# A change to a kernel

A Trainium2 kernel in raw Bass. Each change is traced through the code before it is run; then its result is given, and at the end why.

## The inputs

From the reference program:

~~~python
D_MODEL = 1024
BATCH = 1
SEQ = 128
DEPTH = 2
DEC_BATCH = 1
DEC_SEQ = 256
PAST_LEN = 128
GRID_W = 64
FN_WIDTH = D_MODEL // 4
FN_GROUPS = 4
FN_GROUP_DIM = FN_WIDTH // FN_GROUPS
DA_WIDTH = D_MODEL // 2
DA_HEADS = 4
DA_VDIM = DA_WIDTH // DA_HEADS
DA_HALF = DA_VDIM // 2
HG_WIDTH = D_MODEL // 4
HG_HEADS = 4
HG_DK = HG_WIDTH // HG_HEADS
HG_DV = HG_WIDTH // HG_HEADS
MIX_WIDTH = FN_WIDTH + DA_WIDTH + HG_WIDTH
PROJ_WIDTH = FN_WIDTH + 3 * DA_WIDTH + 5 * HG_WIDTH
CHUNK = 64
Q_BLOCK = 128
ROPE_THETA = 10000.0
N_EXPERTS = 64
TOP_K = 8
N_GROUPS = 8
TOPK_GROUPS = 4
D_EXPERT = 128
D_SHARED = 128
ROUTED_SCALE = 2.5
EPS = 1e-6
kernel_name = "hybrid_fnet_diffattn_hgrn2_moe_dit_step"
_drawn_inputs = setup_inputs
def setup_inputs(seed: int = 0) -> dict:
    key = jax.random.key(seed)
    ks = jax.random.split(key, 26)
    def nrm(k, shape, s):
        return jax.random.normal(k, shape, jnp.float32) * s
    return {
        'x_prompt': nrm(ks[0], (BATCH, SEQ, D_MODEL), 1.0),
        'x_sample': nrm(ks[1], (DEC_BATCH, DEC_SEQ, D_MODEL), 1.0),
        'cache_k': nrm(ks[2], (DEC_BATCH, DEPTH, PAST_LEN, DA_HEADS, 2 * DA_HALF), 1.0),
        'cache_v': nrm(ks[3], (DEC_BATCH, DEPTH, PAST_LEN, DA_HEADS, DA_VDIM), 1.0),
        'state_hgrn': nrm(ks[4], (DEC_BATCH, DEPTH, 2, HG_HEADS, HG_DK, HG_DV), 0.5),
        'c': nrm(ks[5], (DEC_BATCH, D_MODEL), 1.0),
        'c_ctx': nrm(ks[6], (D_MODEL,), 1.0),
        'w_ada': nrm(ks[7], (DEPTH, D_MODEL, 6 * D_MODEL), 0.5 * D_MODEL ** -0.5),
        'b_ada': nrm(ks[8], (DEPTH, 6 * D_MODEL), 0.02),
        'norm_g': 1.0 + nrm(ks[9], (DEPTH, 2, D_MODEL), 0.02),
        'w_in': nrm(ks[10], (DEPTH, D_MODEL, PROJ_WIDTH), D_MODEL ** -0.5),
        'w_fourier': nrm(ks[11], (DEPTH, FN_WIDTH, FN_WIDTH), FN_WIDTH ** -0.5),
        'lambdas': nrm(ks[12], (DEPTH, 4, DA_HALF), 0.1),
        'attn_norm_g': 1.0 + nrm(ks[13], (DEPTH, DA_VDIM), 0.02),
        'lower_bounds': nrm(ks[14], (DEPTH, 2, HG_WIDTH), 1.0),
        'hg_norm_g': 1.0 + nrm(ks[15], (DEPTH, HG_DV), 0.02),
        'w_out': nrm(ks[16], (DEPTH, MIX_WIDTH, D_MODEL), MIX_WIDTH ** -0.5),
        'w_router': nrm(ks[17], (DEPTH, D_MODEL, N_EXPERTS), D_MODEL ** -0.5),
        'router_bias': nrm(ks[18], (DEPTH, N_EXPERTS), 0.01),
        'w_gate': nrm(ks[19], (DEPTH, N_EXPERTS, D_MODEL, D_EXPERT), D_MODEL ** -0.5),
        'w_up': nrm(ks[20], (DEPTH, N_EXPERTS, D_MODEL, D_EXPERT), D_MODEL ** -0.5),
        'w_down': nrm(ks[21], (DEPTH, N_EXPERTS, D_EXPERT, D_MODEL), D_EXPERT ** -0.5),
        'ws_gate': nrm(ks[22], (DEPTH, D_MODEL, D_SHARED), D_MODEL ** -0.5),
        'ws_up': nrm(ks[23], (DEPTH, D_MODEL, D_SHARED), D_MODEL ** -0.5),
        'ws_down': nrm(ks[24], (DEPTH, D_SHARED, D_MODEL), D_SHARED ** -0.5),
        'final_g': 1.0 + nrm(ks[25], (D_MODEL,), 0.02),
    }
def setup_inputs(seed=0):
    import zlib
    import numpy as np
    out = dict(_drawn_inputs(seed))
    spreads = {}
    factors = {'state_hgrn': 5.483, 'hg_norm_g': 2.892, 'final_g': 2.779}
    for name, (base, spread) in spreads.items():
        noise = np.random.default_rng([zlib.crc32(name.encode()), seed]).standard_normal(out[name].shape)
        drawn = base * np.exp(spread * noise) if base else spread * noise
        out[name] = jnp.asarray(drawn.astype(out[name].dtype))
    for name, factor in factors.items():
        out[name] = (out[name] * factor).astype(out[name].dtype)
    return out
~~~

## The kernel

This version passes the check below. Parts that the changes do not touch are left out, as marked.

~~~python
from contextlib import ExitStack
import concourse.bass as bass
from concourse import mybir
F32 = mybir.dt.float32
F32R = mybir.dt.float32r
U8 = mybir.dt.uint8
I32 = mybir.dt.int32
U32 = mybir.dt.uint32
ALU = mybir.AluOpType
ACT = mybir.ActivationFunctionType
AX = mybir.AxisListType
P = 128
# ... lines 13 to 36 left out
    out, at = {}, 0
# ... lines 38 to 41 left out
class Signal:
    def __init__(self, sem, start=0, layer=1):
        self.sem, self.start, self.layer = sem, start, layer
    def at(self, l, n):
        return self.start + l * self.layer + n
class InOrder:
    def __init__(self, eng, sem):
        self.eng, self.sem, self.n = eng, sem, 0
    def after(self, ins):
        self.n += 1
        ins.then_inc(self.sem, 1)
        self.eng.wait_ge(self.sem, self.n)
class Banks:
    def __init__(self, banks, full, empty, depth):
        self.banks, self.full_sem, self.empty_sem = banks, full, empty
# ... lines 57 to 60 left out
    def plan(self, phase, stage, n, bank=None, each=1):
# ... lines 62 to 66 left out
    def plan_one(self, phase, stage, i, bank, each=1):
# ... lines 68 to 71 left out
    def _at(self, stage, i, more, phase=None):
# ... lines 73 to 75 left out
    def bank_of(self, stage, i=0):
        return self.banks[self.uses[self.phase][stage, i][0]]
    def claim(self, pe, stage, i=0, more=0):
        b, v = self._at(stage, i, more)
        pe.wait_ge(self.empty_sem[b], v + 1)
        return self.banks[b]
    def filled(self, ins, stage, i=0):
        ins.then_inc(self.full_sem[self.uses[self.phase][stage, i][0]], 1)
    def read(self, eng, stage, i=0, more=0, phase=None):
        b, v = self._at(stage, i, more + 1, phase)
        eng.wait_ge(self.full_sem[b], v)
        return self.banks[b]
    def emptied(self, ins, stage, i=0):
        ins.then_inc(self.empty_sem[self.uses[self.phase][stage, i][0]], 1)
    def wait_emptied(self, eng, stage, i=0, more=0):
        b, v = self._at(stage, i, more + 1)
        eng.wait_ge(self.empty_sem[b], v + 1)
def trunk_program(nc, T, CF, CM, y_prompt, y_sample, new_k, new_v, new_state):
    DEPTH, _, _, DH, VD = T["cache_k"].shape[1], 0, 0, T["cache_k"].shape[3], T["cache_k"].shape[4]
    D = T["x_prompt"].shape[2]
    NJ = D // P
    NTILE = (T["x_prompt"].shape[1] + T["x_sample"].shape[1]) // P
    TOK = NTILE * P
    SPAN = (slice(0, P), slice(P, TOK))
    DK = VD // 2
    HH, HK = T["state_hgrn"].shape[3], T["state_hgrn"].shape[4]
    HW = HH * HK
    DA = DH * VD
    FN = T["w_fourier"].shape[1]
    E = T["w_router"].shape[2]
# ... lines 106 to 108 left out
    PROJ = T["w_in"].shape[2]
    KEYS = TOK + T["cache_k"].shape[2]
    SCALE = DK ** -0.5
# ... lines 112 to 114 left out
    with ctx:
        def sb(name, shape, dt=F32):
            return ctx.enter_context(nc.sbuf_tensor(name, shape, dt))
        def sem(name):
            return ctx.enter_context(nc.semaphore(name))
# ... lines 120 to 147 left out
        mixT = big[:, :].rearrange("p (j t) -> p j t", j=NJ)
# ... lines 149 to 171 left out
        eps_t = sb("eps_t", [P, 1])
        cond = sb("cond", [P, 2, NJ])
        scond = sb("scond", [P, NJ, 2])
        mod = sb("mod", [P, 6, NJ, 2])
        gain = sb("gain", [P, NJ, 2])
        mod_rows = sb("mod_rows", [P, 2, D])
# ... lines 178 to 185 stand in the diff
        w_four = mixer(2, FN)
        w_router = sb("w_router", [P, NJ, E])
        cache_k = mixer(DA)
        cache_v = mixer(DA)
        state0 = sb("state0", [P, 4, HK])
# ... lines 191 to 196 left out
        qT = mixer(DH, TOK)
        kT = mixer(DH, KEYS)
# ... lines 199 to 207 left out
        rden = sb("rden", [P, NTILE * DH, 2])
# ... lines 209 to 212 left out
        att = logf
        att_r = sb("att_r", [P, 2, NTILE * DH])
        u_fn = mixer(NTILE, FN)
        ho = u_fn
        four1 = xT[:, :, :, :].rearrange("p a j s -> p (a j s)")[:, 0:4 * TOK].rearrange("p (c t) -> p c t", t=TOK)
        att_sq = part(0, 4, DA)
# ... lines 219 to 221 left out
        gate_o = mixer(NTILE, HW)
# ... lines 223 to 231 left out
        st_out = sb("st_out", [P, 4, HK])
        st_mid = sb("st_mid", [P, 4, HK])
        ho_sq = big[:, 6 * TOK:8 * TOK].rearrange("p (i f) -> p i f", i=NTILE)
        ho_r = sb("ho_r", [P, 2, NTILE * HH])
        edge = sb("edge", [P, 4])
        tick = sb("tick", [P, 1])
        at = [0]
# ... lines 239 to 283 left out
        ident = const("ident")
        rows_dram = nc.dram_tensor("rows_scratch", (TOK, D), F32, kind="Internal").ap()
        sums_dram = nc.dram_tensor("sums_scratch", (TOK * TOP_K, D), F32, kind="Internal").ap()
        banks = Banks([ctx.enter_context(nc.psum_tensor(f"bank{b}", [P, 512], F32)) for b in range(8)],
                      [sem(f"bank{b}_full") for b in range(8)], [sem(f"bank{b}_empty") for b in range(8)], DEPTH)
# ... lines 289 to 291 left out
        banks.turn = 0
        UNITS = [(t, hd) for t in range(NTILE) for hd in range(DH)]
        NU = len(UNITS)
        for l in range(DEPTH):
            before_h = (("ada0", 2), ("ms1", 1), ("modT0", 2), ("ada1", 2), ("modT1", 2)) if l == 0 else (("ms1", 1),)
            for stage, n in before_h + (
                             ("hif", NTILE), ("hbg", NTILE), ("fn", NTILE), ("hq", 2), ("q", DH), ("k", DH), ("rotq", 2), ("v", NTILE),
# ... lines 299 to 307 left out
            for stage, n in (("st", 2), ("ho", 2)):
                banks.plan(f"layer{l}", stage, n)
            ring6 = 0
            for u in range(NU + 3):
                if u < NU:
                    for m in range(2):
                        banks.plan_one(f"layer{l}", "sc", 2 * u + m, ring6 % 6)
                        ring6 += 1
                if 2 <= u < NU + 2:
                    banks.plan_one(f"layer{l}", "wT", u - 2, ring6 % 6)
                    ring6 += 1
# ... lines 319 to 325 stand in the diff
                banks.plan(f"layer{l}", stage, n)
            banks.plan(f"layer{l}", "sh", 2, [7, 0])
            banks.plan(f"layer{l}", "places", 1, [6])
            banks.plan(f"layer{l}", "ranks", 1, [7])
            banks.plan(f"layer{l}", "ysh", 2 * NTILE, [0, 1, 2, 3, 4, 5])
# ... lines 331 to 341 left out
        params_in = sem("params_in")
        slot_full = [sem(f"slot{s}_full") for s in range(NSLOT)]
        slot_read = sem("slot_read")
        aT_zero = Signal(sem("aT_zero"))
# ... lines 346 to 349 left out
        one_hots = Signal(sem("one_hots"), 0, NTILE)
        tokens_ready = Signal(sem("tokens_ready"))
# ... lines 352 to 354 left out
        sums_used = Signal(sem("sums_used"), 0, 4 * NTILE - 2)
        sums_weighed = Signal(sem("sums_weighed"), 0, 2)
        gates_spread = Signal(sem("gates_spread"))
        taken_ready = Signal(sem("taken_ready"))
        windows_split = Signal(sem("windows_split"))
        less_ready = Signal(sem("less_ready"))
        sil_ready = Signal(sem("sil_ready"), 0, NUNITS)
        y_summed = Signal(sem("y_summed"), 0, NTILE)
        results_out = sem("results_out")
        y_out = sem("y_out")
        squared = Signal(sem("squared"), 0, 2 * NJ)
        h_ready = Signal(sem("h_ready"), 0, 2 * NJ)
        h_scaled = Signal(sem("h_scaled"), 0, 4)
        h_late_ready = Signal(sem("h_late_ready"), 0, 2 * NJ)
        scond_ready = sem("scond_ready")
        ones_ready = sem("ones_ready")
        rope_done = Signal(sem("rope_done"))
        fgate_ready = Signal(sem("fgate_ready"))
        logf_ready = Signal(sem("logf_ready"))
        kk_ready = Signal(sem("kk_ready"))
        lam_sum = Signal(sem("lam_sum"))
        lam_exp = Signal(sem("lam_exp"))
        ecum_ready = Signal(sem("ecum_ready"))
        qdec_ready = Signal(sem("qdec_ready"))
        kdec_ready = Signal(sem("kdec_ready"))
        diff_ready = Signal(sem("diff_ready"), 0, NLEV)
        fac_ready = Signal(sem("fac_ready"), 0, NLEV)
# ... lines 382 to 387 stand in the diff
        wts_ready = Signal(sem("wts_ready"), 0, NU)
        anorm_ready = Signal(sem("anorm_ready"), 0, NTILE)
        h_hi_ready, h_lo_ready = Signal(sem("h_hi_ready"), 0, NJ), Signal(sem("h_lo_ready"), 0, NJ)
        scond_spread = sem("scond_spread")
        x_ready = Signal(sem("x_ready"), 1, 2)
# ... lines 393 to 399 left out
        w_ada_v = T["w_ada"].rearrange("l (p j) n -> l p j n", j=NJ)
        w_in_v = T["w_in"].rearrange("l (p j) n -> l p j n", j=NJ)
        w_out_v = T["w_out"].rearrange("l (c p) n -> l p c n", p=P)
        w_gate_v = T["w_gate"].rearrange("l e (p j) f -> l e p (j f)", j=NJ)
        w_up_v = T["w_up"].rearrange("l e (p j) f -> l e p (j f)", j=NJ)
        w_down_v = T["w_down"]
        w_gate_all = T["w_gate"].rearrange("l e (p j) f -> (l e) p (j f)", j=NJ)
        w_up_all = T["w_up"].rearrange("l e (p j) f -> (l e) p (j f)", j=NJ)
        w_down_all = T["w_down"].rearrange("l e f d -> (l e) f d")
# ... lines 409 to 481 left out
        unit_fill = {unit_of("q", 0, 1): ("q", DH - 1), unit_of("k", 0, 1): ("k", DH - 1), unit_of("v", 0, 1): ("v", NTILE - 1),
                     unit_of("fn+hq", 0, 0): ("fn", NTILE - 1), unit_of("fn+hq", 0, 1): ("hq", 1),
                     unit_of("hif", 0, 1): ("hif", NTILE - 1), unit_of("hbg", 0, 1): ("hbg", NTILE - 1)}
        w_used = Signal(sem("w_used"), 0, NUNIT - len(unit_fill))
        w_hi_ready, w_lo_ready = Signal(sem("w_hi_ready"), 0, NUNIT), Signal(sem("w_lo_ready"), 0, NUNIT)
# ... lines 487 to 493 left out
        def slot_released(sp, l, b):
# ... lines 495 to 500 left out
                sp.wait_ge(w_lo_ready.sem, w_lo_ready.at(l, 2 * split_blocks[l].index(prev) + 2))
            elif prev in last_fill[l]:
                banks.read(sp, *last_fill[l][prev])
            else:
# ... lines 505 to 511 stand in the diff
        @block.sync
        def _(sp):
            sp.dma_start(rows[:, 0, :], T["x_prompt"][0]).then_inc(consts_in, 16)
            sp.dma_start(rows[:, 1:3, :], T["x_sample"][0].rearrange("(i p) d -> p i d", p=P)).then_inc(consts_in, 16)
            sp.dma_start(consts[:, :], CF).then_inc(consts_in, 16)
            sp.dma_start(masks_f, CM.rearrange("m p t -> p m t")).then_inc(consts_in, 16)
            sp.dma_start(cond[:, 0, :], T["c_ctx"].rearrange("(p j) -> p j", j=NJ)).then_inc(consts_in, 16)
            sp.dma_start(cond[:, 1, :], T["c"][0].rearrange("(p j) -> p j", j=NJ)).then_inc(consts_in, 16)
            sp.dma_start(lb_all[:, :, :], T["lower_bounds"].rearrange("l d w -> l (d w)").partition_broadcast(P))\
              .then_inc(consts_in, 16)
            for l in range(DEPTH):
# ... lines 523 to 540 left out
                banks.read(sp, "hgT", 1)
# ... lines 542 to 553 left out
            sp.dma_start(final_g, T["final_g"].partition_broadcast(P)).then_inc(final_g_in, 16)
# ... lines 555 to 563 left out
        def _(pool):
            def over_partitions(ap):
                return ap.partition_broadcast(P)
# ... lines 567 to 571 left out
            pool.iota(tie_col[:, :], [[0, 1]], base=E - 1, channel_multiplier=-1, allow_small_or_imprecise_dtypes=True).then_inc(ids_ready, 1)
            pool.wait_ge(ids_ready, 1)
            for l in range(DEPTH):
                pool.dma_start(b_ada[:, l, :, :], T["b_ada"][l].rearrange("(m p j) -> p m j", p=P, j=NJ)).then_inc(mod_params_in, 16)
                pool.dma_start(norm_g[:, l, :, :], T["norm_g"][l].rearrange("m (p j) -> p m j", j=NJ)).then_inc(mod_params_in, 16)
# ... lines 577 to 584 stand in the diff
                    (w_four[:, :, :], T["w_fourier"][l].rearrange("(c p) n -> p c n", p=P)),
                    (w_router[:, :, :], T["w_router"][l].rearrange("(p j) e -> p j e", j=NJ)),
                    (cache_k[:, :], T["cache_k"][0][l].rearrange("t h d -> t (h d)")),
                    (cache_v[:, :], T["cache_v"][0][l].rearrange("t h d -> t (h d)")),
                    (state0[:, :, :], T["state_hgrn"][0][l].rearrange("d (a b) k v -> (b k) (d a) v", b=2)),
# ... lines 590 to 601 left out
                banks.read(pool, "ho", 1)
                for i, src in enumerate((T["ws_gate"][l].rearrange("(p j) f -> p (j f)", j=NJ),
                                         T["ws_up"][l].rearrange("(p j) f -> p (j f)", j=NJ), T["ws_down"][l])):
# ... lines 605 to 630 left out
        def _(pe):
            mm = nc.tensor.matmul
            tr = nc.tensor.transpose
            pe.wait_ge(consts_in, 16 * NCONST)
# ... lines 635 to 638 left out
            for t in range(NTILE):
                for half in range(2):
                    bk = banks.claim(pe, "xT", 2 * t + half)
                    for j in range(4):
                        last = tr(bk[:, j * P:(j + 1) * P], rows[:, t, 4 * half + j:D:NJ], ident)
                    banks.filled(last, "xT", 2 * t + half)
            pe.wait_ge(scond_spread, 1)
            def mean_square(l, stage):
# ... lines 647 to 650 left out
                banks.filled(last, stage)
            for l in range(DEPTH):
# ... lines 653 to 660 left out
                def modulation_product(m):
                    for half in range(2):
                        b = block_of(l + m // 6, f"ada{m % 6}", half)
                        w = block_in(pe, l + m // 6, b).rearrange("p (j n) -> p j n", j=4)
                        for c in range(2):
# ... lines 666 to 671 left out
                            if half == 1:
                                banks.filled(last, f"ada{m}", c)
# ... lines 674 to 770 left out
                pe.wait_ge(params_in, l * (16 * NPARAM) + 16 * NPARAM)
# ... lines 772 to 774 left out
                def over_tokens():
                    for c in range(2):
                        for k, (cc, cl) in enumerate((("c_ctx", "c_lat"), ("s_ctx", "s_lat"))):
# ... lines 778 to 784 left out
                            banks.filled(last, "four1", 2 * c + k)
                def over_channels():
                    for c in range(2):
# ... lines 788 to 791 left out
                        banks.filled(last, "zT", c)
                def fourier_out():
                    for c in range(2):
# ... lines 795 to 798 left out
                        banks.filled(last, "fnT", c)
                modulation_product(2)
                for n in range(NLEV):
# ... lines 802 to 812 left out
                    for t in range(NTILE):
                        for odd in range(2):
                            use = (n * NTILE + t) * 2 + odd
                            bk = banks.claim(pe, "lev", use)
                            r = slice(HK * odd, HK * (odd + 1))
# ... lines 818 to 820 left out
                            banks.filled(last, "lev", use)
                pe.wait_ge(kdec_ready.sem, kdec_ready.at(l, 1))
                for i, tiles in enumerate(((0, 0), (1, 2))):
# ... lines 824 to 828 left out
                    banks.filled(last, "st", i)
# ... lines 830 to 832 left out
                for odd in range(2):
                    bk = banks.claim(pe, "ho", odd)
                    r = slice(HK * odd, HK * (odd + 1))
                    for t in range(NTILE):
                        for c in range(2):
                            hd = 2 * c + odd
                            out = bk[:, (2 * t + c) * HK:(2 * t + c + 1) * HK]
                            v = hv[:, t, hd * HK:(hd + 1) * HK]
                            last = mm(out, aT[:, 0, t, hd * P:(hd + 1) * P], v, start=True, stop=(t == 0))
# ... lines 842 to 846 left out
                    banks.filled(last, "ho", odd)
                pe.wait_ge(rope_done.sem, rope_done.at(l, 1))
                banks.wait_emptied(pe, "ckT")
                for u in range(NU + 3):
                    if u < NU:
                        t, hd = UNITS[u]
                        keys = slice(0, P) if t == 0 else slice(P, KEYS)
                        for m in range(2):
                            bk = banks.claim(pe, "sc", 2 * u + m)
                            r = slice(m * DK, (m + 1) * DK)
                            last = mm(bk[:, 0:keys.stop - keys.start], qT[r, hd, t * P:(t + 1) * P], kT[r, hd, keys],
                                      start=True, stop=True)
                            banks.filled(last, "sc", 2 * u + m)
                    if 2 <= u < NU + 2:
# ... lines 861 to 863 left out
                        for i in range(1 if UNITS[v][0] == 0 else 3):
                            last = tr(bk[:, i * P:(i + 1) * P], wts[:, v % 2, i * P:(i + 1) * P], ident)
                        banks.filled(last, "wT", v)
                    if u >= 3:
                        v = u - 3
                        t, hd = UNITS[v]
                        if hd == 0:
                            obk = banks.claim(pe, "o", t)
                        banks.wait_emptied(pe, "wT", v)
                        srcs = [val[:, 0, :]] if t == 0 else [val[:, 1, :], val[:, 2, :], cache_v[:, :]]
                        for i, src in enumerate(srcs):
                            last = mm(obk[:, hd * P:(hd + 1) * P], wT[:, v % 2, i * P:(i + 1) * P], src[:, hd * VD:(hd + 1) * VD],
                                      start=(i == 0), stop=(i == len(srcs) - 1))
# ... lines 877 to 894 stand in the diff
                    banks.wait_emptied(pe, "hgT", c)
                for t in range(NTILE):
                    banks.wait_emptied(pe, "oT", t)
                def square_summed(j):
# ... lines 899 to 903 left out
                    if j == NJ - 1:
                        banks.filled(ins, "ms2")
                for half in range(2):
                    w = block_in(pe, l, block_of(l, "out", half)).rearrange("p (c n) -> p c n", c=4)
                    for j in range(NJ):
# ... lines 909 to 911 left out
                        for c in range(4):
                            last = mm(bk[:, 0:TOK], w[:, c, j:D:NJ], mixT[:, 4 * half + c, :],
                                      start=(half == 0 and c == 0), stop=(half == 1 and c == 3))
                        if half == 1:
                            banks.filled(last, "out", j)
# ... lines 917 to 930 left out
                banks.filled(last, "router")
                for half in range(2):
                    for t in range(NTILE):
                        bk = banks.claim(pe, "hr", 2 * t + half)
                        for j in range(4):
                            last = tr(bk[:, j * P:(j + 1) * P], h[:, 4 * half + j, t * P:(t + 1) * P], ident)
                        banks.filled(last, "hr", 2 * t + half)
                modulation_turned(5)
                pe.wait_ge(shared_in, 48 * (l + 1))
                def shared_up(k, tiles):
# ... lines 941 to 944 left out
                    if tiles[-1] == NJ - 1:
                        banks.filled(last, "sh", k)
# ... lines 947 to 958 left out
                banks.filled(last, "places")
# ... lines 960 to 962 left out
                banks.filled(mm(bk[:, 0:E], ones[0:E, :], is_less[0:E, :], start=True, stop=True), "ranks")
# ... lines 964 to 966 left out
                banks.filled(mm(bk[0:1, 0:E + NXW], expert_col[:, :], owner[0:E, :], start=True, stop=True), "owner")
# ... lines 968 to 972 left out
                banks.filled(last, "table")
                banks.wait_emptied(pe, "sh", 1)
                for t in range(NTILE):
                    for c in range(2):
# ... lines 977 to 979 left out
                        banks.filled(last, "ysh", 2 * t + c)
# ... lines 981 to 1066 left out
        def _(act_e):
# ... lines 1068 to 1070 left out
            act_e.wait_ge(consts_in, 16 * NCONST)
# ... lines 1072 to 1075 left out
            def squares_of_x(state):
                act_e.wait_ge(x_ready.sem, state)
                for j in range(NJ):
                    af(squares[:, j, :], x[:, j, :], ACT.Square).then_inc(squared.sem, 1)
# ... lines 1080 to 1082 left out
            def rows_of_modulation(l, m):
                if m >= (2 if l == 0 else 4):
                    banks.read(act_e, f"modT{m - 2}", 1)
                for c in range(2):
                    bk = banks.read(act_e, f"ada{m}", c)
                    banks.emptied(af(mod_rows[:, m % 2, c * 512:(c + 1) * 512], bk[:, :], ACT.Copy), f"ada{m}", c)
            for l in range(DEPTH):
                banks.enter("layer", l)
                def split(units):
                    for u in units:
# ... lines 1093 to 1095 left out
                        af(w_hi[u % 2][:, :], unit_src(l, u), ACT.Copy).then_inc(w_hi_ready.sem, 1)
# ... lines 1097 to 1100 left out
                def h_high(nth):
                    late_modulated(nth, 0, 0)
                    for j in range(NJ):
# ... lines 1104 to 1107 left out
                        af(h_hi[:, j, :], h[:, j, :], ACT.Copy).then_inc(h_hi_ready.sem, 1)
                squares_of_x(x_ready.at(l, 0))
                if l == 0:
                    rows_of_modulation(l, 0)
# ... lines 1112 to 1114 left out
                if l == 0:
                    rows_of_modulation(l, 1)
# ... lines 1117 to 1119 left out
                def heads_out(stage, dst):
                    for i in range(DH):
                        bk = banks.read(act_e, stage, i)
                        banks.emptied(af(dst[:, i, 0:TOK], bk[:, 0:TOK], ACT.Copy), stage, i)
                for t in range(NTILE):
                    bk = banks.read(act_e, "hif", t)
                    af(hv[:, t, :], bk[:, 0:HW], ACT.Copy)
                    af(logf[:, t, 0:HW], bk[:, HW:2 * HW], ACT.Sigmoid)
                    banks.emptied(af(kk[:, t, 0:HW], bk[:, HW:2 * HW], ACT.Sigmoid, scale=-1.0), "hif", t)
                split(range(4, 6))
                for t in range(NTILE):
                    bk = banks.read(act_e, "hbg", t)
                    af(logf[:, t, HW:2 * HW], bk[:, 0:HW], ACT.Sigmoid)
                    af(kk[:, t, HW:2 * HW], bk[:, 0:HW], ACT.Sigmoid, scale=-1.0)
                for t in range(NTILE):
                    bk = banks.read(act_e, "hbg", t)
                    banks.emptied(af(gate_o[:, t, :], bk[:, HW:2 * HW], ACT.Silu), "hbg", t)
                split(range(6, 7))
                for t in range(NTILE):
                    bk = banks.read(act_e, "fn", t)
                    banks.emptied(af(u_fn[:, t, :], bk[:, 0:FN], ACT.Copy), "fn", t)
# ... lines 1141 to 1150 left out
                for g in range(4):
                    bk = banks.read(act_e, "kkT", g)
                    banks.emptied(af(kkT[:, g, :], bk[:, 0:TOK], ACT.Copy), "kkT", g)
                for g in range(4):
                    bk = banks.read(act_e, "cum", g)
                    banks.emptied(af(cum[:, g, :], bk[:, 0:TOK], ACT.Copy), "cum", g)
# ... lines 1157 to 1166 left out
                banks.emptied(af(k_rows[:, :], bk[:, :], ACT.Copy), "k_rows")
                bk = banks.read(act_e, "ckT")
                banks.emptied(af(kT[:, :, TOK:KEYS], bk[:, :].rearrange("p (a t) -> p a t", a=DH), ACT.Copy), "ckT")
                for n in range(NLEV):
                    if n == 1:
                        rows_of_modulation(l, 2)
                    if n == 3:
                        rows_of_modulation(l, 3)
                    act_e.wait_ge(diff_ready.sem, diff_ready.at(l, n + 1))
                    if n < CUTS:
                        w = HALVES[n]
                        for d in range(2):
                            dv = flat(diff[:, 2 * d:2 * d + 2, :]).rearrange("p (b w) -> p b w", w=2 * w)
                            early, late = (-1.0, 1.0) if d == 0 else (1.0, -1.0)
                            af(dv[:, :, 0:w], dv[:, :, 0:w], ACT.Exp, scale=early)
                            last = af(dv[:, :, w:2 * w], dv[:, :, w:2 * w], ACT.Exp, scale=late)
                    else:
                        after(af(inverse, diff[:, 0:2, :], ACT.Exp, scale=-1.0))
                        last = af(diff[:, 0:2, :], diff[:, 0:2, :], ACT.Exp)
                    last.then_inc(fac_ready.sem, 1)
                    if n == 1:
                        for i in range(4):
                            bk = banks.read(act_e, "four1", i)
                            banks.emptied(af(four1[:, i, :], bk[:, 0:TOK], ACT.Copy), "four1", i)
                    if n == 2:
                        for c in range(2):
                            bk = banks.read(act_e, "zT", c)
                            banks.emptied(af(zT[:, c, :], bk[:, 0:TOK], ACT.Copy), "zT", c)
                    if n == 3:
                        for c in range(2):
                            bk = banks.read(act_e, "fnT", c)
                            banks.emptied(af(mixT[:, c, :], bk[:, 0:TOK], ACT.Copy), "fnT", c)
                for odd in range(2):
                    bk = banks.read(act_e, "ho", odd)
                    src = bk[:, 0:6 * HK].rearrange("p (i a d) -> p i a d", i=NTILE, a=2)
# ... lines 1202 to 1207 stand in the diff
                        act_e.wait_ge(ntop_ready.sem, ntop_ready.at(l, u + 1))
                        for m in range(2):
                            bk = banks.read(act_e, "sc", 2 * u + m)
                            ins = af(prob[:, u % 2, m, 0:nk], bk[:, 0:nk], ACT.Exp, bias=ntop[:, u % 2, m:m + 1],
                                     scale=SCALE, accum_out=den[:, u % 2, m:m + 1])
                            banks.emptied(ins, "sc", 2 * u + m)
                    if 2 <= u < NU + 2:
                        v = u - 2
# ... lines 1216 to 1243 stand in the diff
                root_of_mean("ms2")
                for j in range(NJ):
                    late_modulated(2, 3, j)
                rows_of_modulation(l, 5)
                bk = banks.read(act_e, "router")
                banks.emptied(af(score[:, :, :].rearrange("p i e -> p (i e)"), bk[:, 0:NTILE * E], ACT.Sigmoid), "router")
                for i in range(2 * NTILE):
                    bk = banks.read(act_e, "hr", i)
                    banks.emptied(af(x_rows[:, i // 2, (i % 2) * 512:(i % 2 + 1) * 512], bk[:, :], ACT.Copy), "hr", i)
                bk = banks.read(act_e, "sh", 0)
                banks.emptied(af(sil_shared, bk[:, 0:TOK], ACT.Silu), "sh", 0)
                for i in range(0, 2 * NTILE):
# ... lines 1256 to 1258 left out
                    banks.emptied(af(y_sum[:, i // 2, (i % 2) * 512:(i % 2 + 1) * 512], bk[:, :], ACT.Copy), "ysh", i)
                def rows_turned(n):
                    bk = banks.read(act_e, "XTa", 0, n)
                    banks.emptied(af(xT[:, n % 2, 0:4, :].rearrange("p j s -> p (j s)"), bk[:, :], ACT.Copy), "XTa")
                def rows_kept(n):
# ... lines 1264 to 1266 left out
                    banks.emptied(af(y_rows[:, n % 3, 0:512], bk[:, :], ACT.Copy), "Ya")
# ... lines 1268 to 1278 left out
                for m in range(4 * NTILE):
# ... lines 1280 to 1286 left out
                    if l + 1 < DEPTH and m == 5:
                        rows_of_modulation(l, 6)
                if l + 1 < DEPTH:
                    rows_of_modulation(l, 7)
            banks.enter("final")
            for i in range(2 * NTILE):
                bk = banks.read(act_e, "rows", i)
                last = af(work[:, i * 512:(i + 1) * 512], bk[:, :], ACT.Square, accum_out=mean_sq[:, i // 2, i % 2:i % 2 + 1])
            last.then_inc(token_sums, 1)
            act_e.wait_ge(token_mean, 1)
            af(token_r[:, 0, :], token_r[:, 1, :], ACT.Sqrt, bias=eps_t[:, :], scale=1.0 / D).then_inc(token_root, 1)
        @block.vector
        def _(dve):
# ... lines 1300 to 1304 left out
            nc.vector.memset(eps_t[:, :], EPS)
            nc.vector.memset(ones[:, :], 1.0).then_inc(ones_ready, 1)
            dve.wait_ge(consts_in, 16 * NCONST)
# ... lines 1308 to 1312 left out
            tt(kk[:, 1:3, :], lb_all[:, :, :], kk[:, 0, :].unsqueeze(1).broadcast_to([P, 2, 2 * HW]), ALU.subtract).then_inc(lb_diff, 1)
# ... lines 1314 to 1320 left out
            after(nc.vector.reciprocal(kk[:, 0, :], kk[:, 0, :]))
# ... lines 1322 to 1324 left out
            def modulation(l, m):
# ... lines 1326 to 1331 left out
                after(tt(mod[:, m % 6, :, :], mod[:, m % 6, :, :], b_ada[:, l + m // 6, m % 6, :].unsqueeze(2).broadcast_to([P, NJ, 2]), ALU.add))
# ... lines 1333 to 1357 left out
            for l in range(DEPTH):
# ... lines 1359 to 1376 left out
                dve.wait_ge(params_in, l * (16 * NPARAM) + 16 * NPARAM)
# ... lines 1378 to 1393 left out
                after(ts(hqT[:, :, :], hqT[:, :, :], HK ** -0.5, None, ALU.mult))
                low_units(l, range(9, NUNIT))
                over_heads = lambda ap: ap.unsqueeze(1).broadcast_to([P, 2, TOK - P])
# ... lines 1397 to 1419 left out
                tt(qd, qd, hqT[:, :, :].rearrange("p c t -> p (c t)").unsqueeze(1).broadcast_to([P, 2, 2 * TOK]), ALU.mult)\
                    .then_inc(qdec_ready.sem, 1)
                def masked(n):
# ... lines 1423 to 1425 left out
                    for t in range(NTILE):
                        for odd in range(2):
                            use = (n * NTILE + t) * 2 + odd
                            bk = banks.read(dve, "lev", use)
                            ins = nc.vector.copy_predicated(aT[:, d, t, :].rearrange("p (a b t) -> p a b t", a=2, b=2)[:, :, odd, :],
                                                            masks[:, n, :].unsqueeze(1).broadcast_to([P, 2, P]),
                                                            bk[:, 0:2 * P].rearrange("p (a t) -> p a t", a=2))
                            banks.emptied(ins, "lev", use)
                def less_middle(n):
# ... lines 1435 to 1437 left out
                    for k, d in enumerate(range(2) if n < CUTS else (n - CUTS,)):
                        cd = blocks(cum[:, 2 * d:2 * d + 2, :])
                        at = w - 1 if d == 0 else w
                        last = tt(blocks(diff[:, 2 * k:2 * k + 2, :]), cd, cd[:, :, at:at + 1].broadcast_to([P, nb, 2 * w]), ALU.subtract)
# ... lines 1442 to 1474 left out
                copy(st_out[0:HK, :, :], sv[0:HK, :, 0:HK])
                banks.emptied(copy(st_out[HK:P, :, :], sv[HK:P, :, HK:P]), "st", 0)
                after(tt(st_mid[:, :, :], state0[:, :, :], edge[:, :].unsqueeze(2).broadcast_to([P, 4, HK]), ALU.mult))
                bk = banks.read(dve, "st", 1)
                sv = bk[:, :].rearrange("p (g n) -> p g n", g=4)
                tt(st_mid[0:HK, :, :], st_mid[0:HK, :, :], sv[0:HK, :, 0:HK], ALU.add)
# ... lines 1481 to 1487 stand in the diff
                            bk = banks.read(dve, "sc", 2 * u + m)
                            last = red(top[:, u % 2, m:m + 1], bk[:, 0:nk], AX.X, ALU.max)
                        after(last)
                        ts(ntop[:, u % 2, :], top[:, u % 2, :], -SCALE, None, ALU.mult).then_inc(ntop_ready.sem, 1)
                    if u >= 1:
                        v = u - 1
                        nk = P if UNITS[v][0] == 0 else KEYS - P
                        for m in range(2):
                            banks.wait_emptied(dve, "sc", 2 * v + m)
                        after(nc.vector.reciprocal(rden[:, v, :], den[:, v % 2, :]))
                        after(stt(rden[:, v, 1:2], rden[:, v, 1:2], neg_lam[:, 0:1], den[:, v % 2, 0:1], ALU.mult, ALU.mult))
                        if v >= 2:
                            banks.read(dve, "wT", v - 2)
                        stt(wts[:, v % 2, 0:nk], prob[:, v % 2, 1, 0:nk], rden[:, v, 1:2], prob[:, v % 2, 0, 0:nk], ALU.mult, ALU.add)\
# ... lines 1502 to 1522 stand in the diff
                dve.wait_ge(x_ready.sem, x_ready.at(l, 1))
                scaled_to_one("ms2")
                modulated(l, 2, 3)
                banks.wait_emptied(dve, "router")
                after(tt(biased[:, :, :], score[:, :, :], r_bias[:, :].unsqueeze(1).broadcast_to([P, NTILE, E]), ALU.add))
# ... lines 1528 to 1533 left out
                other = gs.unsqueeze(2).broadcast_to([P, NTILE, NG, NG])
                own = gs.unsqueeze(3).broadcast_to([P, NTILE, NG, NG])
# ... lines 1536 to 1538 left out
                after(tt(cmp_b[:, :, :], cmp_b[:, :, :], const("tie").unsqueeze(1).broadcast_to([P, NTILE, NG * NG]), ALU.mult))
# ... lines 1540 to 1544 left out
                wide = lambda ap: ap.unsqueeze(2).broadcast_to([P, NTILE * NG, PG])
# ... lines 1546 to 1558 left out
                after(nc.vector.reciprocal(wsum[:, :], wsum[:, :]))
                places = banks.read(dve, "places")
                count = places[:, 0:NTILE * E].rearrange("p (i e) -> p i e", i=NTILE)
                over_tiles_e = lambda ap: ap.unsqueeze(1).broadcast_to([P, NTILE, E])
# ... lines 1563 to 1581 left out
                tt(own_span[0:E, :, :], spans[0:E, :, :], ident[0:E, 0:E].unsqueeze(1).broadcast_to([E, 2, E]), ALU.mult)
# ... lines 1583 to 1743 left out
def kernel(**inputs):
# ... lines 1745 to 1751 left out
    T = {name: nc.dram_tensor("in_" + name, a.shape, mybir.dt.from_np(a.dtype), kind="ExternalInput").ap()
# ... lines 1753 to 1761 left out
~~~

## The check

Each version is built for the chip and then run in the instruction-level simulator with its race detector on. The run must end, and the outputs must be finite and agree with the reference within bounds. A version can fail by a data race, a semaphore race, a deadlock, NaN or inf, wrong values, a read of memory that it has not written, or a refusal by the build. The simulator fills memory that was never written with NaN and refuses most reads of bytes that still belong to an earlier tile. The race detector takes semaphore waits and drains, with what follows from them, as order. Queue order serves between TensorE's matmuls and transposes, except in the row-tile case below; on another engine it does not order a compute instruction's write after an earlier compute instruction's read, whatever the distance. It also counts as data races, when nothing orders them, two engines on one PSUM bank and 32-partition quadrant, reads included; two matmuls from different row tiles of one tiling mode into one bank and quadrant; and two Pool instructions in which different Q7 cores both read or both write the same 16 partitions, the cores being counted from each operand's start partition. A wait on an engine's compute instruction covers its earlier compute instructions. Most reads of SBUF or PSUM bytes last written under another tensor's name are refused, padding included.

## Change 1, to the kernel above

~~~diff
--- before.py
+++ after.py
@@ -178,8 +178,8 @@
         scond_wide = sb("scond_wide", [P, NJ, GROUP])
         b_ada = sb("b_ada", [P, DEPTH, 6, NJ])
         norm_g = sb("norm_g", [P, DEPTH, 2, NJ])
-        attn_g = sb("attn_g", [P, VD])
-        hg_g = sb("hg_g", [P, HK])
+        attn_g = sb("attn_g", [P, 1])
+        hg_g = sb("hg_g", [P, 1])
         lambdas = sb("lambdas", [P, 4, DK])
         lam_init = sb("lam_init", [P, 2])
         r_bias = sb("r_bias", [P, E])
@@ -319,7 +319,7 @@
                 if u >= 3 and UNITS[u - 3][1] == 0:
                     banks.plan_one(f"layer{l}", "o", UNITS[u - 3][0], 6 + UNITS[u - 3][0] % 2)
             banks.turn = 0
-            for stage, n in (("ada4", 2), ("oT", NTILE), ("hgT", 2), ("modT4", 2)):
+            for stage, n in (("ada4", 2), ("hgT", 2), ("oT", NTILE), ("modT4", 2)):
                 banks.plan(f"layer{l}", stage, n)
             for stage, n in (("out", NJ), ("ms2", 1), ("ada5", 2), ("router", 1),
                              ("hr", 2 * NTILE), ("modT5", 2)):
@@ -382,6 +382,7 @@
         pairs_summed = Signal(sem("pairs_summed"))
         pair_ready = Signal(sem("pair_ready"), 0, NLEV)
         sums_ready = Signal(sem("sums_ready"))
+        head_roots_ready = Signal(sem("head_roots_ready"))
         roots_ready = Signal(sem("roots_ready"))
         hnorm_ready = Signal(sem("hnorm_ready"))
         ntop_ready = Signal(sem("ntop_ready"), 0, NU)
@@ -505,7 +506,7 @@
                 sp.wait_ge(slot_read, reads_before[l] + reads_to(l, prev + 1))
         last_x_in_ring = max(n for n in range(NUNITS) if n % XBUF >= NTILE)
         last_in_ring = max(n for i, (n, _) in enumerate(loads) if i % XSLOT >= XSLOT - NSLOT)
-        NCONST, NPARAM = 7, 10
+        NCONST, NPARAM = 7, 11
         def uses_of(i, bufs=3):
             return sum(1 for n in range(NUNITS) if n % bufs == i)
         block = ctx.enter_context(nc.Block())
@@ -577,8 +578,9 @@
             for l in range(DEPTH):
                 pool.wait_ge(x_ready.sem, x_ready.at(l, 0))
                 for dst, src in (
-                    (attn_g[:, :], over_partitions(T["attn_norm_g"][l])),
-                    (hg_g[:, :], over_partitions(T["hg_norm_g"][l])),
+                    (attn_g[:, :], T["attn_norm_g"][l].rearrange("(p one) -> p one", one=1)),
+                    (hg_g[0:HK, :], T["hg_norm_g"][l].rearrange("(p one) -> p one", one=1)),
+                    (hg_g[HK:P, :], T["hg_norm_g"][l].rearrange("(p one) -> p one", one=1)),
                     (lambdas[:, :, :], over_partitions(T["lambdas"][l])),
                     (lam_init[:, :], over_partitions(T["lam_init"][l])),
                     (r_bias[:, :], over_partitions(T["router_bias"][l])),
@@ -877,18 +879,18 @@
                         if hd == DH - 1:
                             banks.filled(last, "o", t)
                 modulation_product(4)
-                for t in range(NTILE):
-                    bk = banks.claim(pe, "oT", t)
-                    pe.wait_ge(anorm_ready.sem, anorm_ready.at(l, t + 1))
-                    for hd in range(DH):
-                        last = tr(bk[:, hd * P:(hd + 1) * P], att[:, t, hd * P:(hd + 1) * P], ident)
-                    banks.filled(last, "oT", t)
                 pe.wait_ge(hnorm_ready.sem, hnorm_ready.at(l, 1))
                 for c in range(2):
                     bk = banks.claim(pe, "hgT", c)
                     for t in range(NTILE):
                         last = tr(bk[:, t * P:(t + 1) * P], gate_o[:, t, c * P:(c + 1) * P], ident)
                     banks.filled(last, "hgT", c)
+                for t in range(NTILE):
+                    bk = banks.claim(pe, "oT", t)
+                    pe.wait_ge(anorm_ready.sem, anorm_ready.at(l, t + 1))
+                    for hd in range(DH):
+                        last = tr(bk[:, hd * P:(hd + 1) * P], att[:, t, hd * P:(hd + 1) * P], ident)
+                    banks.filled(last, "oT", t)
                 modulation_turned(4)
                 for c in range(2):
                     banks.wait_emptied(pe, "fnT", c)
@@ -1202,6 +1204,12 @@
                     of_heads = lambda ap: ap.rearrange("p i (a b d) -> p i a b d", a=2, b=2)[:, :, :, odd, :]
                     af(of_heads(ho[:, :, :]), src, ACT.Copy)
                     banks.emptied(af(of_heads(ho_sq), src, ACT.Square), "ho", odd)
+                def squared_heads(t):
+                    banks.wait_emptied(act_e, "o", t)
+                    for hd in range(DH):
+                        head = slice(hd * VD, (hd + 1) * VD)
+                        last = af(att_sq[:, t, head], att[:, t, head], ACT.Square, accum_out=att_r[:, 0, t * DH + hd:t * DH + hd + 1])
+                    return last
                 for u in range(NU + 3):
                     if u < NU:
                         nk = P if UNITS[u][0] == 0 else KEYS - P
@@ -1216,28 +1224,19 @@
                         nk = P if UNITS[v][0] == 0 else 3 * P
                         bk = banks.read(act_e, "wT", v)
                         banks.emptied(af(wT[:, v % 2, 0:nk], bk[:, 0:nk], ACT.Copy), "wT", v)
-                    if u >= 3 and UNITS[u - 3][1] == DH - 1:
-                        t = UNITS[u - 3][0]
-                        bk = banks.read(act_e, "o", t)
-                        for hd in range(DH):
-                            head = slice(hd * VD, (hd + 1) * VD)
-                            r = t * DH + hd
-                            af(att[:, t, head], bk[:, head], ACT.Identity, scale=rden[:, r, 0:1])
-                            last = af(att_sq[:, t, head], bk[:, head], ACT.Square, scale=rden[:, r, 0:1], accum_out=att_r[:, 0, r:r + 1])
-                        banks.emptied(last, "o", t)
-                    if u == NU:
-                        af(att_r[:, 1, 0:1], eps_t[:, :], ACT.Sqrt)
-                banks.wait_emptied(act_e, "o", NTILE - 1)
+                    if u >= 2 * DH and u % DH == 0:
+                        squared_heads(u // DH - 2)
                 act_e.wait_ge(sums_ready.sem, sums_ready.at(l, 1))
-                af(att_r[:, 1, :], att_r[:, 0, :], ACT.Sqrt, bias=eps_t[:, :], scale=1.0 / VD)
-                af(ho_r[:, 1, :], ho_r[:, 0, :], ACT.Sqrt, bias=eps_t[:, :], scale=1.0 / HK).then_inc(roots_ready.sem, 1)
-                rows_of_modulation(l, 4)
-                for t in range(NTILE):
-                    bk = banks.read(act_e, "oT", t)
-                    banks.emptied(af(mixT[:, 2:6, t * P:(t + 1) * P], bk[:, :].rearrange("p (a t) -> p a t", a=DH), ACT.Copy), "oT", t)
+                af(ho_r[:, 1, :], ho_r[:, 0, :], ACT.Sqrt, bias=eps_t[:, :], scale=1.0 / HK).then_inc(head_roots_ready.sem, 1)
+                after(squared_heads(NTILE - 1))
+                af(att_r[:, 1, :], att_r[:, 0, :], ACT.Sqrt, bias=eps_t[:, :], scale=1.0 / VD).then_inc(roots_ready.sem, 1)
                 for c in range(2):
                     bk = banks.read(act_e, "hgT", c)
-                    banks.emptied(af(mixT[:, 6 + c, :], bk[:, 0:TOK], ACT.Copy), "hgT", c)
+                    banks.emptied(af(mixT[:, 6 + c, :], bk[:, 0:TOK], ACT.Identity, scale=hg_g[:, 0:1]), "hgT", c)
+                rows_of_modulation(l, 4)
+                for t in range(NTILE):
+                    bk = banks.read(act_e, "oT", t)
+                    banks.emptied(af(mixT[:, 2:6, t * P:(t + 1) * P], bk[:, :].rearrange("p (a t) -> p a t", a=DH), ACT.Identity, scale=attn_g[:, 0:1]), "oT", t)
                 for j in range(NJ):
                     banks.wait_emptied(act_e, "out", j)
                     af(squares[:, j, :], x[:, j, :], ACT.Square).then_inc(squared.sem, 1)
@@ -1481,7 +1480,15 @@
                 banks.emptied(tt(st_mid[HK:P, :, :], st_mid[HK:P, :, :], sv[HK:P, :, HK:P], ALU.add), "st", 1)
                 dve.wait_ge(lam_exp.sem, lam_exp.at(l, 1))
                 after(stt(neg_lam[:, :], lam_s[:, 1:2], lam_s[:, 0:1], lam_init[:, 0:1], ALU.subtract, ALU.subtract))
+                heads_a = lambda ap: ap.rearrange("p (a d) -> p a d", a=DH)
+                heads_h = lambda ap: ap.rearrange("p i (a d) -> p (i a) d", a=HH)
+                def divided(t):
+                    bk = banks.read(dve, "o", t)
+                    banks.emptied(tt(heads_a(att[:, t, :]), heads_a(bk[:, :]),
+                                     rden[:, t * DH:(t + 1) * DH, 0].unsqueeze(2).broadcast_to([P, DH, VD]), ALU.mult), "o", t)
                 for u in range(NU + 1):
+                    if u >= 2 * DH and u % DH == 0:
+                        divided(u // DH - 2)
                     if u < NU:
                         nk = P if UNITS[u][0] == 0 else KEYS - P
                         for m in range(2):
@@ -1502,21 +1509,17 @@
                             .then_inc(wts_ready.sem, 1)
                 for odd in range(2):
                     banks.wait_emptied(dve, "ho", odd)
-                heads_a = lambda ap: ap.rearrange("p (a d) -> p a d", a=DH)
-                heads_h = lambda ap: ap.rearrange("p i (a d) -> p (i a) d", a=HH)
                 red(ho_r[:, 0, :], heads_h(ho_sq[:, :, :]), AX.X, ALU.add).then_inc(sums_ready.sem, 1)
-                tt(heads_h(gate_o[:, :, :]), heads_h(gate_o[:, :, :]), hg_g[:, :].unsqueeze(1).broadcast_to([P, NTILE * HH, HK]), ALU.mult)
-                for t in range(NTILE):
-                    banks.wait_emptied(dve, "o", t)
-                    tt(heads_a(att[:, t, :]), heads_a(att[:, t, :]), attn_g[:, :].unsqueeze(1).broadcast_to([P, DH, VD]), ALU.mult)
+                dve.wait_ge(head_roots_ready.sem, head_roots_ready.at(l, 1))
+                after(nc.vector.reciprocal(ho_r[:, 0, :], ho_r[:, 1, :]))
+                after(tt(heads_h(ho[:, :, :]), heads_h(ho[:, :, :]), ho_r[:, 0, :].unsqueeze(2).broadcast_to([P, NTILE * HH, HK]), ALU.mult))
+                tt(gate_o[:, :, :], gate_o[:, :, :], ho[:, :, :], ALU.mult).then_inc(hnorm_ready.sem, 1)
+                divided(NTILE - 1)
                 dve.wait_ge(roots_ready.sem, roots_ready.at(l, 1))
-                nc.vector.reciprocal(att_r[:, 0, :], att_r[:, 1, :])
-                after(nc.vector.reciprocal(ho_r[:, 0, :], ho_r[:, 1, :]))
+                after(nc.vector.reciprocal(att_r[:, 0, :], att_r[:, 1, :]))
                 for t in range(NTILE):
                     tt(heads_a(att[:, t, :]), heads_a(att[:, t, :]),
                        att_r[:, 0, t * DH:(t + 1) * DH].unsqueeze(2).broadcast_to([P, DH, VD]), ALU.mult).then_inc(anorm_ready.sem, 1)
-                after(tt(heads_h(ho[:, :, :]), heads_h(ho[:, :, :]), ho_r[:, 0, :].unsqueeze(2).broadcast_to([P, NTILE * HH, HK]), ALU.mult))
-                tt(gate_o[:, :, :], gate_o[:, :, :], ho[:, :, :], ALU.mult).then_inc(hnorm_ready.sem, 1)
                 modulation(l, 4)
                 gated_residual("out", 2)
                 gain_of(l, 4, 1).then_inc(x_ready.sem, 1)
~~~

### Trace

1. The hunks, in order.
 - `attn_g` and `hg_g` shrink to `[P, 1]`.
 - The bank plan puts "hgT" before "oT".
 - The semaphore `head_roots_ready` is added.
 - `NPARAM` goes from 10 to 11.
 - Pool loads the gains as columns, `hg_g` in two halves.
 - TensorE turns `gate_o` before `att`.
 - ScalarE no longer evacuates "o". It squares `att` from SBUF, takes the two roots apart, and applies the gains at the mixT copies.
 - VectorE evacuates "o" in `divided`.
 - VectorE finishes the HGRN norm before the attention norm.

2. Gains. VD = 128, so `attn_g[:, 0:1]` holds one gain per partition. After the oT transpose, a partition is a channel within one head. HK = 64: for hgT, partition p is channel 128c+p, so its gain index is p mod 64, which the halves `hg_g[0:HK, :]` and `hg_g[HK:P, :]` supply. Multiplying after the transpose gives the same product as multiplying before it. All 128 partitions are loaded. A per-partition scale with a PSUM input is an operand form that ScalarE takes.

3. The parameter count. The printed entries are attn_g, hg_g twice, lambdas, lam_init, r_bias, w_four, w_router, cache_k, cache_v and state0, which make 11. Layer 0 waits for 176 and layer 1 for 352. ScalarE has no printed wait here, but it reads hgT, which TensorE fills after `hnorm_ready`, and VectorE gives that after its own `params_in` wait. Layer 1's reload waits for `x_ready.at(1, 0)` = 3. That follows the "out" products, which wait for hgT and oT to be emptied. The gains are ordered both ways.

4. Can the unit loop lock? NTILE = 3, DH = 4, NU = 12.
 - VectorE calls `divided(0)` at u=8, `divided(1)` at u=12 and `divided(2)` after the loop. "o" 0 is filled by TensorE at its u=6, which needs weights through unit 5, written by VectorE at u=6 at the latest.
 - "o" 1 is filled at TensorE's u=10, needing wT 8, whose stt is at VectorE's u=9. VectorE reaches u=12 after that.
 - TensorE's u=11 claims bank 6 for "o" 2 and waits for "o" 0 to be emptied, which happens at VectorE's u=8.
 - ScalarE's `squared_heads(0)` and `squared_heads(1)` sit at the ends of u=8 and u=12, after VectorE has started those trips. No cycle appears.

5. Is `divided` legal and ordered? It takes one tensor from PSUM and one from SBUF, writing fp32 to SBUF; the Trainium skill's PSUM page allows VectorE one PSUM tensor input. The index t*DH..t*DH+3 matches UNITS, and each rden row was written under `after`. `att` overlays `logf`. The "o" fill follows TensorE's wait on `wts_ready`, an increment that covers VectorE's earlier accesses to logf. This closes.

6. The squares and roots. `squared_heads` waits until `divided` has emptied "o", then reads att. `after(squared_heads(NTILE - 1))` puts all twelve accumulators before the Sqrt. `roots_ready` follows the squares, so VectorE's rewrite of att comes after ScalarE's reads. The removed Sqrt of eps_t produced only a value that was overwritten later.

7. The HGRN path. VectorE's `red` raises `sums_ready`; ScalarE's Sqrt raises `head_roots_ready`; VectorE's reciprocal may then rewrite `ho_r[:, 0, :]`. The products follow under `after`, and `hnorm_ready` comes from the last. ho_sq shares bytes with mixT rows 6 and 7, and ScalarE writes those rows after `sums_ready`. Each increment has a single source.

8. The tail's bank order. With `banks.turn = 0` and rotation over eight banks, ada4 takes 0 and 1, hgT 2 and 3, oT 4 to 6, modT4 7 and 0. TensorE issues in that same order. HGRN needs no TensorE result after "ho", so `hnorm_ready` arrives; `divided(2)` then empties "o" 2, ScalarE raises `roots_ready`, and oT proceeds. ScalarE empties ada4 after hgT and before oT, which suffices for modT4. No deadlock.

9. Who else relied on the old order of hgT and oT? The sync engine has the unchanged line `banks.read(sp, "hgT", 1)`. Previously TensorE filled oT 0 to 2 and then hgT 0 and 1, so hgT 1 full implied that every transpose of both att and gate_o was finished. Now hgT 1 is filled when only `hnorm_ready` has passed. At that point TensorE still has to run `tr(..., att[:, t, ...], ident)` for t = 0, 1, 2.

10. What else can be pending when hgT 1 becomes full? When hgT 1 becomes full, VectorE has raised `hnorm_ready` but may not have run `divided(2)`, and none of the `anorm_ready` products need be finished. At that fill ScalarE may still be reading att in `squared_heads(2)`. So att is written and read by three engines after hgT 1 is full. The only printed condition on release at that line is the hgT fill.

11. What does the sync engine load next? Lines 542 to 553 are left out, and so is the allocation of `logf`. The printed names show mixer-time storage (`qT`, `kT`, `u_fn`, `gate_o`, the caches) made by `mixer(...)`, and rings with `XBUF`, `XSLOT` and `last_in_ring`. A sync-engine wait on the formerly last TensorE read of the mixer is the form of a guard before loading over that storage. gate_o is `mixer(NTILE, HW)`; `att = logf` is a mixer-time tensor of the same kind. If logf lies in the reloaded area, the DMA could write it while att is live, and no printed line orders them. The Trainium skill's overview makes the engines independent unless a semaphore stands between them.

12. Could another wait cover att? The pool's `banks.read(pool, "ho", 1)` is earlier and unchanged. Waits in `slot_released` concern weight slots, and their printed lines name fills and splits, not oT. Nothing printed makes the sync engine wait for oT or `anorm_ready` near line 540.

13. Weighing. The arithmetic, parameter count, bank plan and unit loop close. The unchanged sync wait does not: its meaning weakened when hgT moved ahead of oT, and by itself it no longer covers att. The remaining doubt is where logf lies and what the hidden loads write. The forecast is a data race between the sync engine's following DMA and the att accesses; wrong values would be secondary to it.

Verdict before the run: it fails with a data race (chance of passing: 30 in 100).

### Result

The version passed the check.

## Why change 1 passed

A near version failed with a semaphore race:

~~~text
SemaphoreRace: DVE (I-15575) waits for semaphore $118 params_in >= 160, which can be met by Pool (I-4602) (incremented it to 16), Pool (I-4603) (incremented it to 32), Pool (I-4604) (incremented it to 48), Pool (I-4605) (incremented it to 64), Pool (I-4606) (incremented it to 80), Pool (I-4607) (incremented it to 96), Pool (I-4608) (incremented it to 112), Pool (I-4609) (incremented it to 128), Pool (I-4610) (incremented it to 144), Pool (I-4611) (incremented it to 160) and also by Pool (I-4603) (incremented it to 32), Pool (I-4604) (incremented it to 48), Pool (I-4605) (incremented it to 64), Pool (I-4606) (incremented it to 80), Pool (I-4607) (incremented it to 96), Pool (I-4608) (incremen [cut]
~~~

From that version to this one:

~~~diff
--- before.py
+++ after.py
@@ -507,5 +507,5 @@
         last_x_in_ring = max(n for n in range(NUNITS) if n % XBUF >= NTILE)
         last_in_ring = max(n for i, (n, _) in enumerate(loads) if i % XSLOT >= XSLOT - NSLOT)
-        NCONST, NPARAM = 7, 10
+        NCONST, NPARAM = 7, 11
         def uses_of(i, bufs=3):
             return sum(1 for n in range(NUNITS) if n % bufs == i)
~~~

The easiest place to break is the count of parameter loads. Each layer now issues 11: `attn_g`, `hg_g` twice, `lambdas`, `lam_init`, `r_bias`, `w_four`, `w_router`, `cache_k`, `cache_v`, `state0`. With 16 per load, `dve.wait_ge(params_in, l * (16 * NPARAM) + 16 * NPARAM)` waits for 176 in layer 0 and 352 in layer 1, so every load is needed. `NCONST, NPARAM = 7, 11` keeps this right.

The near version differs only there. It had 10, so the wait was for 160 while 11 loads raise the semaphore. The message lists I-4602 to I-4611, ten increments, and then a second set starting at I-4603: any ten of the eleven would do, and one tensor could still be in flight. The message gives the deciding rule, that different increments must not be able to meet one wait unless those it did not count are ordered after the wait or after the ones it counted; the code gives the numbers. The Trainium skill's DMA page supports it: nothing orders DMAs across the 16 engines, and only the full increment means all data landed.

ScalarE reads `hg_g` and `attn_g` behind VectorE's wait, through `hnorm_ready` and `anorm_ready`. Layer 1's reload waits for `x_ready.at(l, 0)`, 3, after those reads.

On a chip. No chip run of this version is shown, and a pass in the simulator leaves that open.

The trace in hindsight. Steps 9 and 12 read the printed waits correctly; steps 11 and 13 went wrong. From `banks.read(sp, "hgT", 1)` they built a race on `att`, calling `logf` a mixer-time tensor like `gate_o` and supposing that the next load covers it. The weakened wait is a fact: a full hgT 1 no longer implies finished oT transposes. The conflict was never established. The printed code gives `att = logf` but nowhere shows `logf` coming from `mixer(...)`, nor names a load over it; `gate_o`, which hgT 1 does still cover, is printed as `mixer(NTILE, HW)`. A race on `att` needs two accesses to the same bytes, and only one was in hand, so the doubt did not support a forecast of a data race. The detector reported no such race in this run.

Step 4 also has a slip: at its u=6 TensorE transposes unit 4, whose weights VectorE writes at u=5, not unit 5 at u=6. Its conclusion stands. Step 3 counted the eleven loads and 176 correctly, closing the risk that the near version met.

To carry over. When a change splits one load into two on a shared semaphore, recount the increments and check that the wait needs all of them, save any ordered after the wait or after the increments it counts. When a reordering weakens a wait, establish that the released access reaches the same bytes before forecasting a race.
